# A change to a kernel

A Trainium2 kernel in Tile. Each change is traced through the code before it is run; then its result is given, and at the end why.

## The inputs

From the reference program:

~~~python
D_MODEL = 1024
BATCH = 1
SEQ = 512
DEPTH = 2
CHUNK = 128
N_MIXERS = 2
N_SGU_LAYERS = (DEPTH + 1) // 2
N_RET_LAYERS = DEPTH // 2
EPS = 1e-6
SGU_WIDTH = D_MODEL
SGU_GROUPS = 8
SGU_GROUP_DIM = SGU_WIDTH // SGU_GROUPS
RET_HEADS = 4
RET_QK_DIM = D_MODEL // RET_HEADS
RET_V_DIM = 2 * D_MODEL // RET_HEADS
RET_QK_WIDTH = RET_HEADS * RET_QK_DIM
RET_V_WIDTH = RET_HEADS * RET_V_DIM
RET_IN_WIDTH = 2 * RET_QK_WIDTH + 2 * RET_V_WIDTH
ROPE_BASE = 10000.0
FFN_HIDDEN = -(-8 * D_MODEL // (3 * 256)) * 256
kernel_name = "hybrid_sgu_retention_trunk"
_drawn_inputs = setup_inputs
def setup_inputs(seed: int = 0) -> dict:
    key = jax.random.key(seed)
    ks = jax.random.split(key, 16)
    f32 = jnp.float32
    def nrm(k, shape, scale):
        return jax.random.normal(k, shape, f32) * scale
    na, nb = N_SGU_LAYERS, N_RET_LAYERS
    x = jax.random.normal(ks[0], (BATCH, SEQ, D_MODEL), f32)
    positions = jnp.broadcast_to(jnp.arange(SEQ, dtype=jnp.int32), (BATCH, SEQ))
    return {
        "x": x,
        "positions": positions,
        "mix_norm_g": 1.0 + nrm(ks[1], (DEPTH, D_MODEL), 0.02),
        "ffn_norm_g": 1.0 + nrm(ks[2], (DEPTH, D_MODEL), 0.02),
        "final_norm_g": 1.0 + nrm(ks[3], (D_MODEL,), 0.02),
        "sgu_w_in": nrm(ks[4], (na, D_MODEL, 2 * SGU_WIDTH), D_MODEL ** -0.5),
        "sgu_w_s": nrm(ks[5], (na, SGU_GROUPS, CHUNK, CHUNK), CHUNK ** -0.5),
        "sgu_b_s": 1.0 + nrm(ks[6], (na, SGU_GROUPS, CHUNK), 0.02),
        "sgu_ln_g": 1.0 + nrm(ks[7], (na, SGU_WIDTH), 0.02),
        "sgu_ln_b": nrm(ks[8], (na, SGU_WIDTH), 0.02),
        "sgu_w_out": nrm(ks[9], (na, SGU_WIDTH, D_MODEL), SGU_WIDTH ** -0.5),
        "ret_w_in": nrm(ks[10], (nb, D_MODEL, RET_IN_WIDTH), D_MODEL ** -0.5),
        "ret_gn_g": 1.0 + nrm(ks[11], (nb, RET_V_WIDTH), 0.02),
        "ret_w_out": nrm(ks[12], (nb, RET_V_WIDTH, D_MODEL), RET_V_WIDTH ** -0.5),
        "ffn_w_gu": nrm(ks[13], (DEPTH, D_MODEL, 2 * FFN_HIDDEN), D_MODEL ** -0.5),
        "ffn_w_down": nrm(ks[14], (DEPTH, FFN_HIDDEN, D_MODEL), FFN_HIDDEN ** -0.5),
    }
def setup_inputs(seed=0):
    import zlib
    import numpy as np
    out = dict(_drawn_inputs(seed))
    spreads = {}
    factors = {'ffn_norm_g': 2.939,
     'final_norm_g': 3.003,
     'sgu_b_s': 3.881,
     'sgu_ln_g': 5.808,
     'sgu_ln_b': 6.458,
     'ret_gn_g': 7.015}
    for name, (base, spread) in spreads.items():
        noise = np.random.default_rng([zlib.crc32(name.encode()), seed]).standard_normal(out[name].shape)
        drawn = base * np.exp(spread * noise) if base else spread * noise
        out[name] = __import__('jax').numpy.asarray(drawn.astype(out[name].dtype))
    for name, factor in factors.items():
        out[name] = (out[name] * factor).astype(out[name].dtype)
    return out
~~~

## The kernel

This version passes the check below.

~~~python
from contextlib import ExitStack
import concourse.bass as bass
import concourse.tile as tile
from concourse import mybir
from concourse.masks import make_identity
from concourse._compat import with_exitstack
F32 = mybir.dt.float32
F32R = mybir.dt.float32r
I32 = mybir.dt.int32
AF = mybir.ActivationFunctionType
ALU = mybir.AluOpType
PSUM = bass.MemoryType.PSUM
P = 128
T = 512
D = 1024
NC = T // P
KD = D // P
FF = 2816
KF = FF // P
HEADS = 4
GROUPS = 8
WAKE = 5
PREP = 3
FETCH = 6
N_GEN = 22
N_RAW = 6
N_TMP = 5
EPS = 1e-6
INV2PI = 0.15915494309189535
TWOPI = 6.283185307179586
def inv2pi_parts():
    parts, rest, bit = [], INV2PI_EXACT, 14
    for _ in range(5):
        whole = rest >> (EXACT_BITS - bit)
        parts.append(float(whole) * 2.0 ** -bit)
        rest -= whole << (EXACT_BITS - bit)
        bit += 12
    return parts
EXACT_BITS = 96
INV2PI_EXACT = 0x28BE60DB9391054A7F09D5F4
class Job:
    def __init__(self, fetch=None, prep=None, run=None):
        self.fetch, self.prep, self.run = fetch, prep, run
def pipeline(jobs):
    n = len(jobs)
    weighted = [i for i, j in enumerate(jobs) if j.prep is not None]
    f = p = 0
    done = 0
    for i, job in enumerate(jobs):
        while f < len(weighted) and f < done + FETCH:
            jobs[weighted[f]].fetch()
            f += 1
        while p < len(weighted) and p < done + PREP:
            jobs[weighted[p]].prep()
            p += 1
        if job.prep is not None:
            done += 1
        job.run()
@with_exitstack
def trunk(ctx, tc, x, positions, mix_g, ffn_g, fin_g, sgu_w_in, sgu_w_s, sgu_b_s, sgu_ln_g, sgu_ln_b,
          sgu_w_out, ret_w_in, ret_gn_g, ret_w_out, ffn_w_gu, ffn_w_down, invf, decay, out):
    nc = tc.nc
    const = ctx.enter_context(tc.tile_pool(name="const", bufs=1))
    xpool = ctx.enter_context(tc.tile_pool(name="xpool", bufs=1))
    gen = ctx.enter_context(tc.tile_pool(name="gen", bufs=N_GEN))
    raws = ctx.enter_context(tc.tile_pool(name="raws", bufs=N_RAW))
    tmp = ctx.enter_context(tc.tile_pool(name="tmp", bufs=N_TMP))
    small = ctx.enter_context(tc.tile_pool(name="small", bufs=2))
    psp = ctx.enter_context(tc.tile_pool(name="psp", bufs=4, space=PSUM))
    W2 = 2 * T
    H = T // 2
    def G(name, dtype=F32, shape=(P, 2, T)):
        return gen.tile(list(shape), dtype, tag="g", name=name)
    def RAW(name, dtype=F32, shape=(P, 4, T)):
        return raws.tile(list(shape), dtype, tag="r", name=name)
    def TMP(name):
        return tmp.tile([P, T], F32, tag="t", name=name)
    def PS(name, shape=(P, 2, T)):
        return psp.tile(list(shape), F32, tag="ps", name=name)
    def f32(t):
        return t.bitcast(F32)
    jobs = []
    def captured(*fns):
        n = len(jobs)
        for fn in fns:
            fn()
        new = jobs[n:]
        del jobs[n:]
        units = []
        for j in new:
            if j.prep is not None or not units:
                units.append([j])
            else:
                units[-1].append(j)
        return units
    def merged(a, b):
        i = j = 0
        while i < len(a) or j < len(b):
            if j == len(b) or (i < len(a) and i * len(b) <= j * len(a)):
                jobs.extend(a[i])
                i += 1
            else:
                jobs.extend(b[j])
                j += 1
    def then(fn):
        jobs.append(Job(run=fn))
    late = []
    def late_one():
        if late:
            late.pop(0)()
    ident = const.tile([P, P], F32, name="ident")
    make_identity(nc, ident)
    ones = const.tile([P, P], F32, name="ones")
    nc.gpsimd.memset(ones, 1.0)
    onesr = const.tile([P, P], F32R, name="onesr")
    nc.vector.tensor_copy(onesr, ones)
    nc.scalar.activation(const.tile([P, 1], F32, name="first"), ones[:, 0:1], AF.Gelu_apprx_tanh)
    wake = PS("wake")
    for _ in range(WAKE):
        nc.tensor.matmul(wake[:, 0, 0:P], ones, ones, start=True, stop=True)
    rows_in = {}
    def load_rows(queue, name, *srcs):
        n = sum(w.shape[0] * w.shape[1] for w in srcs) // P
        rows_in[name] = const.tile([n, P], F32, name=f"{name}_rows")
        r = 0
        for w in srcs:
            k = w.shape[0] * w.shape[1] // P
            queue.dma_start(rows_in[name][r:r + k], w.rearrange("l (m p) -> (l m) p", p=P))
            r += k
    def rows_to_cols(name):
        n = rows_in[name].shape[0]
        ps = PS(f"{name}_ps")
        nc.tensor.transpose(ps[:, 0, 0:n], rows_in[name], ident[0:n, 0:n])
        cols = const.tile([P, n], F32, name=f"{name}_cols")
        nc.vector.tensor_copy(cols, ps[:, 0, 0:n])
        return lambda m: cols[:, m:m + 1]
    def fetch_tile(name, w, k0, nk, slices):
        wr = G(f"wr_{name}")
        c = 0
        for c0, n in slices:
            src = w[k0 * P:(k0 + nk) * P, c0:c0 + n].rearrange("(a p) n -> p a n", p=P)
            nc.sync.dma_start(wr[:, 0:nk, c:c + n], src)
            c += n
        return wr
    def split(src, name, nk=2, cols=None):
        wh, wl = G(f"wh_{name}", F32R), G(f"wl_{name}", F32R)
        h, l, s = wh[:, 0:nk, :], wl[:, 0:nk, :], src[:, 0:nk, :]
        if cols is None:
            nc.scalar.activation(h, s, AF.Copy)
            nc.vector.tensor_tensor(l, s, f32(h), ALU.subtract)
        else:
            for a in range(nk):
                nc.scalar.activation(h[:, a, :], s[:, a, :], AF.Copy, scale=cols[a])
                nc.vector.scalar_tensor_tensor(l[:, a, :], s[:, a, :], cols[a], f32(h[:, a, :]), ALU.mult, ALU.subtract)
        return wh, wl
    class Weights:
        def __init__(self, name, w, k0, slices, col_of=None):
            self.name, self.w, self.k0, self.slices = name, w, k0, slices
            self.cols = None if col_of is None else [col_of(k0 + a) for a in range(2)]
        def fetch(self):
            self.raw = fetch_tile(self.name, self.w, self.k0, 2, self.slices)
        def prep(self):
            self.h, self.l = split(self.raw, self.name, 2, self.cols)
    def three(o, ah, al, bh, bl, start, stop):
        nc.tensor.matmul(o, ah, bh, start=start, stop=False, skip_group_check=True)
        nc.tensor.matmul(o, ah, bl, start=False, stop=False, skip_group_check=True)
        nc.tensor.matmul(o, al, bh, start=False, stop=stop, skip_group_check=True)
    XH = xpool.tile([P, KD, T], F32R, name="XH")
    XL = xpool.tile([P, KD, T], F32R, name="XL")
    X = xpool.tile([P, NC, D], F32, name="X")
    def project_t(name, w, slices, evac, col_of=None, halves=False, mid=None):
        ws = [Weights(f"{name}_{kp}", w, 2 * kp, slices, col_of) for kp in range(KD // 2)]
        ps = []
        def run(kp, t0, t1):
            if not ps:
                ps.extend(PS(f"ps_{name}_{i}") for i in range(2))
            for m in range(4):
                o = ps[m // 2][:, m % 2, t0:t1]
                for a in range(2):
                    k = 2 * kp + a
                    sl = slice(m * P, (m + 1) * P)
                    first = k == 0 and (t1 == T)
                    three(o, ws[kp].h[:, a, sl], ws[kp].l[:, a, sl], XH[:, k, t0:t1], XL[:, k, t0:t1],
                          first, k == KD - 1)
        for kp in range(KD // 2):
            if halves:
                jobs.append(Job(ws[kp].fetch, ws[kp].prep, lambda kp=kp: run(kp, H, T)))
                if kp in (0, 2):
                    then(late_one)
            else:
                jobs.append(Job(ws[kp].fetch, ws[kp].prep, lambda kp=kp: run(kp, 0, T)))
            if mid and kp in mid:
                then(mid[kp])
        if halves:
            for kp in range(KD // 2):
                then(lambda kp=kp: run(kp, 0, H))
                if mid and ("h", kp) in mid:
                    then(mid["h", kp])
        then(lambda: evac(ps))
    def project_n(name, w, slices, evac, col_of=None):
        ws = [Weights(f"{name}_{kp}", w, 2 * kp, slices, col_of) for kp in range(KD // 2)]
        ps = []
        def run(kp):
            if not ps:
                ps.extend(PS(f"ps_{name}_{i}") for i in range(2))
            for c in range(NC):
                natural_step(ps[c // 2][:, c % 2, :], c, kp, (ws[kp].h, ws[kp].l))
        for kp in range(KD // 2):
            jobs.append(Job(ws[kp].fetch, ws[kp].prep, lambda kp=kp: run(kp)))
        then(lambda: evac(ps))
    def natural_step(o, c, kp, w):
        wh, wl = w
        for a in range(2):
            k = 2 * kp + a
            sl = slice(c * P, (c + 1) * P)
            three(o, XH[:, k, sl], XL[:, k, sl], wh[:, a, :], wl[:, a, :], k == 0, k == KD - 1)
    PRODUCTS = ("P1", "P7", "P6", "Q4", "P5", "P2", "P3")
    def seven(name, w, r0, np_, c1, c2, A, evac, mid=None):
        steps = [(s, min(2, np_ - s)) for s in range(0, np_, 2)]
        raw = {}
        parts = {}
        acc = {}
        def load(key, i, j, s, nk):
            raw[key, s] = fetch_tile(f"{name}_{key}_{s}", w, r0 + i * np_ + s, nk, ((c1, T) if j == 0 else (c2, T),))
        def fetch(p, s, nk):
            if p == "P1":
                load("b11", 0, 0, s, nk)
            elif p == "P7":
                load("b12", 0, 1, s, nk)
                load("t", 1, 1, s, nk)
            elif p == "Q4":
                load("b21", 1, 0, s, nk)
            elif p == "P2":
                load("b21", 1, 0, s, nk)
            elif p == "P3":
                load("b22", 1, 1, s, nk)
        def add(dst, other, s, nk):
            d, o = raw[dst, s][:, 0:nk, :], raw[other, s][:, 0:nk, :]
            nc.vector.tensor_tensor(d, d, o, ALU.add)
        def prep(p, s, nk):
            use = {"P1": "b11", "P7": "t", "P6": "t", "Q4": "t", "P5": "b12", "P2": "b21", "P3": "b22"}[p]
            extra = {"P7": "b12", "P6": "b11", "Q4": "b21", "P5": "b11"}.get(p)
            if extra:
                add(use, extra, s, nk)
            parts[p, s] = split(raw[use, s], f"{name}_{p}_{s}", nk)
        chain = {"P1": "X", "P7": "Y", "P6": "X", "Q4": "Y", "P5": "X", "P2": "Z", "P3": "X"}
        opens = ("P1", "P7", "P2")
        closes = ("Q4", "P2", "P3")
        def matmuls(p, s, nk, c):
            o = acc[chain[p]]
            ah, al = A(p)
            wh, wl = parts[p, s]
            cs = slice(c * P, (c + 1) * P)
            for a in range(nk):
                k = s + a
                three(o[:, c, :], ah[:, k, cs], al[:, k, cs], wh[:, a, :], wl[:, a, :],
                      p in opens and k == 0, p in closes and k == np_ - 1)
        def run(p, s, nk):
            if p in opens and s == 0:
                acc[chain[p]] = PS(f"{chain[p]}_{name}")
            last = p == PRODUCTS[-1]
            if s == 0:
                i = PRODUCTS.index(p)
                for q in PRODUCTS[i:i + 3]:
                    A(q)
            if not last:
                for c in range(2):
                    matmuls(p, s, nk, c)
            elif s + nk == np_:
                for c in range(2):
                    for s_, nk_ in steps:
                        matmuls(p, s_, nk_, c)
                    if c == 0:
                        late_one()
                        late_one()
                    evac(p, acc, c)
                return
            if s + nk == np_:
                evac(p, acc, None)
                if mid and p in mid:
                    mid[p]()
        for p in PRODUCTS:
            for s, nk in steps:
                jobs.append(Job(lambda p=p, s=s, nk=nk: fetch(p, s, nk),
                                lambda p=p, s=s, nk=nk: prep(p, s, nk),
                                lambda p=p, s=s, nk=nk: run(p, s, nk)))
    def combos(name, raw, np_):
        made = {}
        sums = {}
        def quarter(i, j):
            return raw[j][:, 0:np_, i * H:(i + 1) * H]
        def new(n, dtype=F32):
            return G(f"{name}_{n}", dtype, (P, 4, H))[:, 0:np_, :]
        def summed(n, a, b, op, dst=None):
            sums[n] = new(n) if dst is None else sums[dst]
            nc.vector.tensor_tensor(sums[n], a, b, op)
        def A(p):
            if p in made:
                return made[p]
            sign = 1.0
            if p == "P1":
                src = quarter(0, 0)
            elif p == "P7":
                summed("S3", quarter(0, 0), quarter(1, 0), ALU.subtract)
                src = sums["S3"]
            elif p == "P6":
                summed("S1", quarter(1, 0), quarter(1, 1), ALU.subtract)
                summed("S2", sums["S1"], quarter(0, 0), ALU.subtract)
                src = sums["S2"]
            elif p == "Q4":
                src = quarter(1, 1)
            elif p == "P5":
                src, sign = sums["S1"], -1.0
            elif p == "P2":
                src = quarter(0, 1)
            else:
                summed("S4", sums["S2"], quarter(0, 1), ALU.add, "S2")
                src, sign = sums["S4"], -1.0
            h, l = new(f"{p}h", F32R), new(f"{p}l", F32R)
            if sign == 1.0:
                nc.scalar.activation(h, src, AF.Copy)
                nc.vector.tensor_tensor(l, src, f32(h), ALU.subtract)
            else:
                nc.scalar.activation(h, src, AF.Copy, scale=sign)
                nc.vector.scalar_tensor_tensor(l, src, sign, f32(h), ALU.mult, ALU.subtract)
            made[p] = (h, l)
            return made[p]
        return A
    def into_x(p, acc, c):
        def plus(i, j, ps, op):
            q = X[:, 2 * i:2 * i + 2, j * T:(j + 1) * T]
            nc.vector.tensor_tensor(q, q, ps, op)
        if p == "P1":
            plus(0, 0, acc["X"], ALU.add)
        elif p == "P7":
            plus(1, 1, acc["Y"], ALU.subtract)
        elif p == "P6":
            plus(1, 0, acc["X"], ALU.add)
        elif p == "Q4":
            plus(1, 0, acc["Y"], ALU.add)
        elif p == "P5":
            plus(1, 1, acc["X"], ALU.subtract)
        elif p == "P2":
            plus(0, 0, acc["Z"], ALU.add)
        elif c == 1:
            plus(0, 1, acc["X"], ALU.subtract)
    def last_rows(name, w, k0, raws, ready):
        where = [(r, a) for r, (get, n) in enumerate(raws) for a in range(n)]
        kt = len(where)
        hl = {}
        ps = {}
        def left(r):
            if r not in hl:
                get, n = raws[r]
                h, l = RAW(f"{name}_h{r}", F32R), RAW(f"{name}_l{r}", F32R)
                for a in range(0, n, 2):
                    v = slice(a, min(a + 2, n))
                    nc.scalar.activation(h[:, v, :], get()[:, v, :], AF.Copy)
                    nc.vector.tensor_tensor(l[:, v, :], get()[:, v, :], f32(h[:, v, :]), ALU.subtract)
                hl[r] = h, l
            return hl[r]
        ws = {(kp, j): Weights(f"{name}_{kp}_{j}", w, k0 + 2 * kp, ((j * T, T),), None)
              for kp in range(kt // 2) for j in range(2)}
        def step(kp, j, c):
            if c not in ps:
                ps[c] = PS(f"ps_{name}_{c}")
            for a in range(2):
                k = 2 * kp + a
                r, i = where[k]
                h, l = left(r)
                cs = slice(c * P, (c + 1) * P)
                wt = ws[kp, j]
                three(ps[c][:, j, :], h[:, i, cs], l[:, i, cs], wt.h[:, a, :], wt.l[:, a, :], k == 0, k == kt - 1)
        n_all = kt // 2 - 2
        for kp in range(n_all):
            for j in range(2):
                t = ws[kp, j]
                jobs.append(Job(t.fetch, t.prep, lambda kp=kp, j=j: [step(kp, j, c) for c in (3, 2, 1, 0)]))
        norm = chunk_norm(name, ready)
        def chunk(c, kps, js):
            for j in js:
                for kp in kps:
                    step(kp, j, c)
        ends = list(range(n_all, kt // 2))
        for j in range(2):
            for kp in ends:
                t = ws[kp, j]
                jobs.append(Job(t.fetch, t.prep, lambda kp=kp, j=j: step(kp, j, 3)))
        then(lambda: norm(3, ps[3]))
        for c in (2, 1, 0):
            then(lambda c=c: chunk(c, ends, (0,)))
            if c < 2:
                then(late_one)
            then(lambda c=c: chunk(c, ends, (1,)))
            then(lambda c=c: norm(c, ps[c]))
        return left
    def rsqrt_cols(src, n, scale, name):
        a = small.tile([P, n], F32, tag="ra", name=f"ra_{name}")
        nc.vector.tensor_scalar(a, src, scale, EPS, ALU.mult, ALU.add)
        return rsqrt_of(a, n, name)
    def rsqrt_of(a, n, name):
        i = small.tile([P, n], I32, tag="ri", name=f"ri_{name}")
        nc.vector.tensor_scalar(i, a.bitcast(I32), 1, None, ALU.logical_shift_right)
        y = small.tile([P, n], F32, tag="ry", name=f"ry_{name}", bufs=4)
        nc.vector.tensor_scalar(y.bitcast(I32), i, -1.0, float(0x5F3759DF), ALU.mult, ALU.add)
        for s in range(3):
            t = small.tile([P, n], F32, tag="rt", name=f"rt_{name}_{s}")
            nc.vector.tensor_tensor(t, y, y, ALU.mult)
            u = small.tile([P, n], F32, tag="ru", name=f"ru_{name}_{s}")
            nc.vector.scalar_tensor_tensor(u, t, -0.5, a, ALU.mult, ALU.mult)
            z = small.tile([P, n], F32, tag="ry", name=f"ry_{name}_{s}", bufs=4)
            nc.vector.scalar_tensor_tensor(z, u, 1.5, y, ALU.add, ALU.mult)
            y = z
        return y
    def rows_of(cols, dst, name):
        ch = small.tile([P, NC], F32R, tag="ch", name=f"ch_{name}")
        nc.vector.tensor_copy(ch, cols)
        cl = small.tile([P, NC], F32R, tag="cl", name=f"cl_{name}")
        nc.vector.tensor_tensor(cl, cols, f32(ch), ALU.subtract)
        ps = PS(f"rp_{name}")
        for i, part in enumerate((ch, cl)):
            dg = tmp.tile([P, NC, P], F32R, tag="t", name=f"dg{i}_{name}")
            nc.vector.tensor_tensor(
                dg, ident[:, None, :].to_broadcast([P, NC, P]), f32(part)[:, :, None].to_broadcast([P, NC, P]), ALU.mult)
            nc.tensor.matmul(ps[:, 0, :], onesr, dg.rearrange("p c t -> p (c t)"), start=(i == 0), stop=(i == 1))
        nc.vector.tensor_copy(dst, ps[:, 0, :])
    def gain_tile(name, g):
        t = G(name, F32, (P, D))
        nc.sync.dma_start(t, g.to_broadcast([P, D]))
        return t
    def chunk_norm(name, ready):
        ss = small.tile([P, NC], F32, tag="ss", name=f"ss_{name}")
        def norm(c, ps):
            xc = X[:, c, :]
            nc.vector.tensor_tensor(xc, xc, ps.rearrange("p j n -> p (j n)"), ALU.add)
            sq = G(f"sq_{name}_{c}", F32, (P, D))
            nc.scalar.activation(sq, xc, AF.Square, accum_out=ss[:, c:c + 1])
            ready(c, norm_factor(ss[:, c:c + 1], f"{name}_{c}"))
        return norm
    def norm_factor(ss, name):
        a, root, r, u, t, z = (small.tile([P, 1], F32, tag=f"nf{i}", name=f"nf{i}_{name}") for i in range(6))
        nc.vector.tensor_scalar(a, ss, 1.0 / D, EPS, ALU.mult, ALU.add)
        nc.scalar.activation(root, a, AF.Sqrt)
        nc.vector.reciprocal(r, root)
        nc.vector.scalar_tensor_tensor(u, r, -0.5, a, ALU.mult, ALU.mult)
        nc.vector.tensor_tensor(t, u, r, ALU.mult)
        nc.vector.scalar_tensor_tensor(z, t, 1.5, r, ALU.add, ALU.mult)
        return z
    def turn(c, src, name):
        ps = PS(f"xT_{name}_{c}", (P, KD, P))
        for k in range(KD):
            nc.tensor.transpose(ps[:, k, :], src[:, k * P:(k + 1) * P], ident)
        cs = slice(c * P, (c + 1) * P)
        nc.scalar.activation(XH[:, :, cs], ps, AF.Copy)
        nc.vector.tensor_tensor(XL[:, :, cs], ps, f32(XH[:, :, cs]), ALU.subtract)
        return ps
    def normed(name, g, more=None):
        gt = []
        def ready(c, r):
            if not gt:
                gt.append(gain_tile(f"g_{name}", g))
            xs = G(f"xs_{name}_{c}", F32, (P, D))
            nc.vector.scalar_tensor_tensor(xs, X[:, c, :], r, gt[0], ALU.mult, ALU.mult)
            def turn_late():
                ps = turn(c, xs, name)
                if more is not None:
                    more(c, ps)
            late.append(turn_late)
        return ready
    ss2 = small.tile([P, NC], F32, tag="ss2", name="ss2", bufs=1)
    w_in = sgu_w_in[0]
    def load_x(c):
        for j in range(2):
            nc.sync.dma_start(X[:, c, j * T:(j + 1) * T], x[c * P:(c + 1) * P, j * T:(j + 1) * T])
    def square_in(c):
        sq = G(f"xq{c}", F32, (P, D))
        if c == 0:
            nc.vector.scalar_tensor_tensor(sq, X[:, c, :], 1.0, X[:, c, :], ALU.mult, ALU.mult, accum_out=ss2[:, c:c + 1])
        else:
            nc.scalar.activation(sq, X[:, c, :], AF.Square, accum_out=ss2[:, c:c + 1])
    load_rows(nc.gpsimd, "mix0", mix_g[0:1])
    load_x(0)
    v0w = [None] * NC
    wr = G("wr_v0_0")
    for a in range(2):
        nc.sync.dma_start(wr[:, a, :], w_in[a * P:(a + 1) * P, D:D + T])
    mix0_col = rows_to_cols("mix0")
    turn(0, X[:, 0, :], "in")
    vps = [PS(f"ps_v0_{i}") for i in range(2)]
    for i in range(NC):
        if i > 0:
            wr = fetch_tile(f"v0_{i}", w_in, 2 * i, 2, ((D, T),))
        if i + 1 < NC:
            load_x(i + 1)
        v0w[i] = split(wr, f"v0_{i}", 2, [mix0_col(2 * i + a) for a in range(2)])
        for c in range(i):
            natural_step(vps[c // 2][:, c % 2, :], c, i, v0w[i])
        for kp in range(i + 1):
            natural_step(vps[i // 2][:, i % 2, :], i, kp, v0w[kp])
        square_in(i)
        if i + 1 < NC:
            turn(i + 1, X[:, i + 1, :], "in")
    rc = rsqrt_cols(ss2, NC, 1.0 / D, "n0")
    v = [[None, None] for _ in range(2)]
    st = [small.tile([P, 2, nc.vector.BN_STATS_DIM], F32, tag=f"bn{c}", name=f"bn{c}", bufs=1) for c in range(NC)]
    def activate_v(j, ps):
        for i in range(2):
            v[i][j] = G(f"v{i}_{j}")
            for a in range(2):
                c = 2 * i + a
                nc.scalar.activation(v[i][j][:, a, :], ps[i][:, a, :], AF.Gelu_apprx_tanh, scale=rc[:, c:c + 1])
                nc.vector.bn_stats(st[c][:, j, :], v[i][j][:, a, :])
    activate_v(0, vps)
    load_rows(nc.gpsimd, "gains", ret_gn_g, sgu_ln_g, sgu_ln_b)
    gain_col = rows_to_cols("gains")
    def gn_col(m):
        return gain_col(m)
    def lng_col(g):
        return gain_col(16 + g)
    def lnb_col(g):
        return gain_col(24 + g)
    wst = G("wst", F32, (P, GROUPS, P))
    add_b = G("add_b", F32, (P, GROUPS, P))
    wsn = G("wsn", F32, (P, GROUPS, P))
    nc.sync.dma_start(wsn, sgu_w_s[0].rearrange("g t s -> t g s"))
    nc.sync.dma_start(add_b, sgu_b_s.to_broadcast([1, GROUPS, P]).rearrange("l g t -> l (g t)").to_broadcast([P, GROUPS * P]).rearrange("p (g t) -> p g t", t=P)
                      if False else sgu_b_s.rearrange("l g t -> l (g t)").to_broadcast([P, GROUPS * P]))
    R = G("R0")[:, 0, :]
    def prepare_mix():
        ps = PS("wsT", (P, GROUPS, P))
        for g in range(GROUPS):
            nc.tensor.transpose(ps[:, g, :], wsn[:, g, :], ident)
        nc.vector.tensor_copy(wst, ps)
        nc.gpsimd.affine_select(
            out=wst, in_=wst, compare_op=ALU.is_ge, fill=0.0, base=0,
            pattern=[[0, GROUPS], [1, P]], channel_multiplier=-1)
    def prepare_bias():
        ps = PS("rowsum", (P, GROUPS, P))
        for j in range(2):
            nc.tensor.matmul(ps[:, 4 * j:4 * j + 4, :], ones, wst[:, 4 * j:4 * j + 4, :], start=True, stop=True)
        for g in range(GROUPS):
            nc.vector.scalar_tensor_tensor(add_b[:, g, :], ps[:, g, :], lnb_col(g), add_b[:, g, :], ALU.mult, ALU.add)
    def normalize_v():
        mv = small.tile([P, NC, 2], F32, tag="mv", name="mv", bufs=1)
        for c in range(NC):
            nc.vector.bn_aggr(mv[:, c, :], st[c].rearrange("p j s -> p (j s)"))
        rs = rsqrt_cols(mv[:, :, 1], NC, 1.0, "ln")
        for j in range(2):
            for c in range(NC):
                vc = v[c // 2][j][:, c % 2, :]
                nc.vector.tensor_scalar(vc, vc, mv[:, c, 0:1], rs[:, c:c + 1], ALU.subtract, ALU.mult)
    def after_v1(ps):
        rows_of(rc, R, "n0")
        activate_v(1, ps)
        normalize_v()
        prepare_mix()
    project_n("v1", w_in, ((D + T, T),), after_v1, mix0_col)
    mx = [None] * KD
    yraw = [None, None]
    def gate_u(j, ps):
        yraw[j] = RAW(f"y{j}")
        for i in range(4):
            g = 4 * j + i
            t = TMP(f"ur{g}")
            nc.vector.tensor_tensor(t, ps[i // 2][:, i % 2, :], R, ALU.mult)
            u = TMP(f"u{g}")
            nc.scalar.activation(u, t, AF.Gelu_apprx_tanh)
            nc.vector.tensor_tensor(yraw[j][:, i, :], u, mx[g // 2][:, g % 2, :], ALU.mult)
    def mix(j):
        for i in range(4):
            g = 4 * j + i
            if i % 2 == 0:
                ps = PS(f"mix{g}")
                mx[g // 2] = G(f"mx{g}")
            for c in range(NC):
                nc.tensor.matmul(ps[:, i % 2, c * P:(c + 1) * P], v[c // 2][j][:, c % 2, i * P:(i + 1) * P], wst[:, g, :],
                                 start=True, stop=True)
            nc.vector.scalar_tensor_tensor(
                mx[g // 2][:, g % 2, :].rearrange("p (c t) -> p c t", t=P), ps[:, i % 2, :].rearrange("p (c t) -> p c t", t=P),
                lng_col(g), add_b[:, None, g, :].to_broadcast([P, NC, P]), ALU.mult, ALU.add)
    def after_u0(ps):
        prepare_bias()
        mix(0)
        gate_u(0, ps)
    def after_u1(ps):
        mix(1)
        gate_u(1, ps)
    project_t("u0", w_in, ((0, T),), after_u0, mix0_col)
    project_t("u1", w_in, ((T, T),), after_u1, mix0_col)
    last_rows("so", sgu_w_out[0], 0, [(lambda j=j: yraw[j], 4) for j in range(2)], normed("f0", ffn_g[0:1]))
    cos_t = [None]
    sin_t = [None]
    CS = const.tile([P, 2, T], F32, name="CS")
    def rotary_tables():
        pos = tmp.tile([P, T], I32, tag="t", name="pos")
        nc.sync.dma_start(pos, positions.to_broadcast([P, T]))
        inv = const.tile([P, 1], F32, name="inv")
        nc.sync.dma_start(inv, invf)
        posf = TMP("posf")
        nc.vector.tensor_copy(posf, pos)
        ang = TMP("ang")
        nc.vector.tensor_scalar(ang, posf, inv, None, ALU.mult)
        ahl = G("ahl")
        ah, al = ahl[:, 0, :], ahl[:, 1, :]
        nc.vector.tensor_copy(ah.bitcast(F32R), ang)
        nc.vector.tensor_tensor(al, ang, ah, ALU.subtract)
        yield
        parts = inv2pi_parts()
        n_terms = [0]
        def frac(t, o):
            n_terms[0] += 1
            n = tmp.tile([P, T], I32, tag="t", name=f"turn{n_terms[0]}")
            nc.vector.tensor_copy(n, t)
            nc.vector.tensor_tensor(o, t, n, ALU.subtract)
            return o
        def times(t, part, plus=None):
            n_terms[0] += 1
            o = TMP(f"turns{n_terms[0]}")
            if plus is None:
                nc.vector.tensor_scalar(o, t, part, None, ALU.mult)
            else:
                nc.vector.scalar_tensor_tensor(o, t, part, plus, ALU.mult, ALU.add)
            return o
        low = times(ah, parts[4])
        low = times(al, parts[3], low)
        low = times(ah, parts[3], low)
        total = G("turns")[:, 0, :]
        nc.vector.scalar_tensor_tensor(total, al, parts[2], low, ALU.mult, ALU.add)
        yield
        for t, part in ((ah, parts[2]), (al, parts[1]), (ah, parts[1]), (al, parts[0]), (ah, parts[0])):
            f = times(t, part)
            f = frac(f, TMP(f"frac{n_terms[0]}"))
            s = TMP(f"sum{n_terms[0]}")
            nc.vector.tensor_tensor(s, total, f, ALU.add)
            frac(s, total)
            yield
        quarter = TMP("quarter")
        nc.vector.tensor_scalar(quarter, total, 0.25, None, ALU.add)
        quarter = frac(quarter, TMP("quarter_turns"))
        nc.scalar.activation(CS[:, 1, :], total, AF.Sin, scale=TWOPI)
        nc.scalar.activation(CS[:, 0, :], quarter, AF.Sin, scale=TWOPI)
    def feed_forward(l, ready, extra=None):
        w = ffn_w_gu[l]
        hraw = [[None, None] for _ in range(3)]
        def where(k):
            seg = min(k // 8, 2)
            return seg, (k - 8 * seg) // 4, k % 4
        def group(j):
            def evac(ps):
                if extra is not None:
                    extra(j)
                sl = G(f"silu{l}_{j}")
                nc.scalar.activation(sl, ps[0], AF.Silu)
                seg, half, pos = where(2 * j)
                if pos == 0:
                    hraw[seg][half] = RAW(f"h{l}_{seg}_{half}")
                nc.vector.tensor_tensor(hraw[seg][half][:, pos:pos + 2, :], sl, ps[1], ALU.mult)
            project_t(f"gu{l}_{j}", w, ((j * 2 * P, 2 * P), (FF + j * 2 * P, 2 * P)), evac, halves=(j == 0))
        def down(i):
            seven(f"dn{l}_{i}", ffn_w_down[l], 8 * i, 4, 0, T, A[i], into_x)
        A = [combos(f"h{l}_{i}", hraw[i], 4) for i in range(2)]
        for j in range(4):
            group(j)
        for i, js in ((0, range(4, 8)), (1, range(8, 11))):
            then(lambda i=i: A[i]("P1"))
            merged(captured(*(lambda j=j: group(j) for j in js)), captured(lambda: down(i)))
        last_rows(f"dn{l}_2", ffn_w_down[l], 16, [(lambda: hraw[2][0], 4), (lambda: hraw[2][1], 2)], ready)
    rsum = {}
    SH = {}
    XR = [None, None]
    def retention_in(c, ps):
        if XR[0] is None:
            for j in range(2):
                XR[j] = RAW(f"xr{j}")
        cs = slice(c * P, (c + 1) * P)
        for j in range(2):
            nc.scalar.activation(XR[j][:, :, cs], ps[:, 4 * j:4 * j + 4, :], AF.Copy)
    rotary = rotary_tables()
    feed_forward(0, normed("r", mix_g[1:2], retention_in), lambda j: next(rotary, None))
    def xA():
        made = {}
        def q(T_, i, j):
            return T_[:, 4 * j:4 * j + 4, i * H:(i + 1) * H]
        def qr(i, j):
            return XR[j][:, :, i * H:(i + 1) * H]
        def pair(n, src, sign):
            hl = RAW(f"x{n}", F32R, (P, 2, 4, H))
            h, l = hl[:, 0], hl[:, 1]
            nc.scalar.activation(h, src, AF.Copy, scale=sign)
            nc.vector.scalar_tensor_tensor(l, src, sign, f32(h), ALU.mult, ALU.subtract)
            return h, l
        s1 = []
        def A(p):
            if p in made:
                return made[p]
            if p in ("P1", "P2", "Q4"):
                i, j = {"P1": (0, 0), "P2": (0, 1), "Q4": (1, 1)}[p]
                made[p] = q(XH, i, j), q(XL, i, j)
            elif p == "P7":
                s3 = G("xS3", F32, (P, 4, H))
                nc.vector.tensor_tensor(s3, qr(0, 0), qr(1, 0), ALU.subtract)
                made[p] = pair(p, s3, 1.0)
            elif p == "P5":
                s1.append(G("xS1", F32, (P, 4, H)))
                nc.vector.tensor_tensor(s1[0], qr(1, 0), qr(1, 1), ALU.subtract)
                made[p] = pair(p, s1[0], -1.0)
            elif p == "P6":
                A("P5")
                nc.vector.tensor_tensor(s1[0], s1[0], qr(0, 0), ALU.subtract)
                made[p] = pair(p, s1[0], 1.0)
            else:
                A("P6")
                nc.vector.tensor_tensor(s1[0], s1[0], qr(0, 1), ALU.add)
                made[p] = pair(p, s1[0], -1.0)
            return made[p]
        return A
    xparts = xA()
    rw = ret_w_in[0]
    zraw = [[None, None] for _ in range(2)]
    def rotate(ps, name):
        cb = CS[:, 0:1, :].to_broadcast([P, 2, T])
        sb = CS[:, 1:2, :].to_broadcast([P, 2, T])
        tc_, ts_ = G(f"tc_{name}"), G(f"ts_{name}")
        nc.vector.tensor_tensor(tc_, ps, cb, ALU.mult)
        nc.vector.tensor_tensor(ts_, ps, sb, ALU.mult)
        nc.vector.tensor_tensor(tc_[:, 0, :], tc_[:, 0, :], ts_[:, 1, :], ALU.subtract)
        nc.vector.tensor_tensor(tc_[:, 1, :], tc_[:, 1, :], ts_[:, 0, :], ALU.add)
        h, l = G(f"{name}h", F32R), G(f"{name}l", F32R)
        nc.scalar.activation(h, tc_, AF.Copy)
        nc.vector.tensor_tensor(l, tc_, f32(h), ALU.subtract)
        return h, l
    OFF = (0, 512, 896, 1152)
    def head(hd):
        st_ = {}
        def after_qk(ps):
            dec = TMP(f"dec{hd}")
            nc.sync.dma_start(dec, decay[hd])
            qh, ql = rotate(ps[0], f"q{hd}")
            kh, kl = rotate(ps[1], f"k{hd}")
            st_["qk"] = dec, qh, ql, kh, kl
            st_["s"] = [const.tile([P, 5 * H], F32R, tag=n, name=f"{n}{hd}") for n in ("sh", "sl")]
        def scores(i):
            dec, qh, ql, kh, kl = st_["qk"]
            sh, sl = st_["s"]
            t0, n = i * P, T - i * P
            if i % 2 == 0:
                st_["sc"] = PS(f"sc{hd}_{i}")
            o = st_["sc"][:, i % 2, 0:n]
            ss_ = slice(i * P, (i + 1) * P)
            for d in range(2):
                three(o, kh[:, d, ss_], kl[:, d, ss_], qh[:, d, t0:T], ql[:, d, t0:T], d == 0, d == 1)
            s = TMP(f"s{hd}_{i}")
            nc.vector.tensor_tensor(s[:, 0:n], o, dec[:, 0:n], ALU.mult)
            h, l = sh[:, OFF[i]:OFF[i] + n], sl[:, OFF[i]:OFF[i] + n]
            nc.scalar.activation(h, s[:, 0:n], AF.Copy)
            nc.vector.tensor_tensor(l, s[:, 0:n], f32(h), ALU.subtract)
        def evac(p, acc, c):
            if p == "P1":
                st_["s1"] = G(f"s1_{hd}")
                nc.scalar.activation(st_["s1"], acc["X"], AF.Copy)
            elif p == "P7":
                st_["y7"] = G(f"y7_{hd}")
                nc.scalar.activation(st_["y7"], acc["Y"], AF.Copy)
            elif p == "P6":
                st_["u2"] = G(f"u2_{hd}")
                nc.scalar.activation(st_["u2"], acc["X"], AF.Copy)
            elif p in ("Q4", "P2"):
                i = 1 if p == "Q4" else 0
                r = st_["u2" if i else "s1"]
                nc.vector.tensor_tensor(r, r, acc["Y" if i else "Z"], ALU.add)
                h, l = G(f"vh{hd}_{i}", F32R), G(f"vl{hd}_{i}", F32R)
                nc.scalar.activation(h, r, AF.Copy)
                nc.vector.tensor_tensor(l, r, f32(h), ALU.subtract)
                st_["v", i] = h, l
            elif p == "P5":
                nc.vector.tensor_tensor(st_["y7"], st_["y7"], acc["X"], ALU.add)
                st_["g", 1] = G(f"sg{hd}_1")
                nc.scalar.activation(st_["g", 1], st_["y7"], AF.Silu, scale=-1.0)
            else:
                if c == 0:
                    st_["g", 0] = G(f"sg{hd}_0")
                nc.scalar.activation(st_["g", 0][:, c, :], acc["X"][:, c, :], AF.Silu, scale=-1.0)
        def values():
            sh, sl = st_["s"]
            ss = small.tile([P, NC], F32, tag="oss", name=f"oss{hd}")
            o = [None, None]
            for i in (1, 0):
                o = PS(f"pv{hd}_{i}")
                for a in (1, 0):
                    t = 2 * i + a
                    for b in range(t + 1):
                        vh, vl = st_["v", b // 2]
                        c0 = OFF[b] + (t - b) * P
                        three(o[:, a, :], sh[:, c0:c0 + P], sl[:, c0:c0 + P], vh[:, b % 2, :], vl[:, b % 2, :], b == 0, b == t)
                    sq = TMP(f"osq{hd}_{t}")
                    nc.scalar.activation(sq, o[:, a, :], AF.Square, accum_out=ss[:, t:t + 1])
                ro = rsqrt_cols(ss[:, 2 * i:2 * i + 2], 2, 1.0 / T, f"o{hd}_{i}")
                for a in range(2):
                    g = st_["g", i][:, a, :]
                    nc.vector.scalar_tensor_tensor(g, o[:, a, :], ro[:, a:a + 1], g, ALU.mult, ALU.mult)
        def turn_z():
            zr = zraw[hd // 2]
            zr[hd % 2] = RAW(f"z{hd}")
            for i in (1, 0):
                ps = PS(f"zT{hd}_{i}", (P, 4, H))
                for m in range(4):
                    for a in range(2):
                        nc.tensor.transpose(ps[:, m, a * P:(a + 1) * P], st_["g", i][:, a, m * P:(m + 1) * P], ident)
                for m in range(4):
                    nc.scalar.activation(zr[hd % 2][:, m, i * H:(i + 1) * H], ps[:, m, :], AF.Copy, scale=gn_col(4 * hd + m))
        def first(mid):
            project_t(f"qk{hd}", rw, ((hd * 256, 256), (D + hd * 256, 256)), after_qk, halves=(hd == 0), mid=mid)
        def second(mid=None):
            seven(f"vg{hd}", rw, 0, 4, 2 * D + hd * T, 4 * D + hd * T, xparts, evac,
                  {"P6": lambda: (scores(0), scores(1)), "Q4": lambda: (scores(2), scores(3)), **(mid or {})})
            if hd < 3:
                then(values)
        return first, second, turn_z, values
    outA = combos("z0", zraw[0], 4)
    heads = [head(hd) for hd in range(HEADS)]
    for hd, (first, second, turn_z, values) in enumerate(heads):
        if hd == 0:
            first({3: lambda: xparts("P5"), ("h", 0): lambda: xparts("P7"), ("h", 1): lambda: xparts("P6"),
                   ("h", 3): lambda: xparts("P3")})
        else:
            first({2: heads[hd - 1][2]} if hd < 3 else None)
        if hd == 3:
            second({"P2": heads[2][2]})
        else:
            second()
    seven("ro0", ret_w_out[0], 0, 4, 0, T, outA, into_x, {"P7": heads[3][3], "P2": heads[3][2]})
    last_rows("ro1", ret_w_out[0], 8, [(lambda j=j: zraw[1][j], 4) for j in range(2)], normed("f1", ffn_g[1:2]))
    fin = []
    def finish(c, r):
        if not fin:
            fin.append(gain_tile("g_fin", fin_g[None, :]))
        o = G(f"o{c}", F32, (P, D))
        nc.vector.scalar_tensor_tensor(o, X[:, c, :], r, fin[0], ALU.mult, ALU.mult)
        nc.sync.dma_start(out[c * P:(c + 1) * P, :], o)
    feed_forward(1, finish)
    pipeline(jobs)
_INS = ["x", "positions", "mix_norm_g", "ffn_norm_g", "final_norm_g", "sgu_w_in", "sgu_w_s", "sgu_b_s", "sgu_ln_g",
        "sgu_ln_b", "sgu_w_out", "ret_w_in", "ret_gn_g", "ret_w_out", "ffn_w_gu", "ffn_w_down"]
def _constants():
    import numpy as np
    half = 128
    invf = (1.0 / (10000.0 ** (np.arange(half) / half))).astype(np.float32).reshape(half, 1)
    log_gamma = np.log1p(-(2.0 ** (-5.0 - np.arange(HEADS)))).astype(np.float32).astype(np.float64)
    diff = (np.arange(T)[None, :] - np.arange(P)[:, None]).astype(np.float64)
    table = np.where(diff >= 0, np.exp(log_gamma[:, None, None] * np.maximum(diff, 0.0)), 0.0) / 16.0
    return {"invf": invf, "decay": table.astype(np.float32)}
def kernel(**inputs):
    import numpy as np
    import concourse.bacc as bacc
    from concourse.bass_utils import run_bass_kernel_spmd
    nc = bacc.Bacc("TRN2", target_bir_lowering=False, num_devices=1, dynamic_dma_scratch_size=2048)
    arrays = {n: np.ascontiguousarray(inputs[n]) for n in _INS}
    arrays["x"] = arrays["x"].reshape(T, D)
    arrays |= _constants()
    arrays = {f"in_{n}": a for n, a in arrays.items()}
    args = [nc.dram_tensor(n, a.shape, mybir.dt.from_np(a.dtype), kind="ExternalInput").ap() for n, a in arrays.items()]
    args.append(nc.dram_tensor("out_0", (T, D), F32, kind="ExternalOutput").ap())
    with tile.TileContext(nc, schedule_with_timeline_sim=True) as tc:
        trunk(tc, *args)
    r = run_bass_kernel_spmd(nc, [arrays], core_ids=[0])
    return np.asarray(r.results[0]["out_0"]).reshape(1, T, D)
~~~

## The check

Each version is built for the chip and then run in the instruction-level simulator with its race detector on. The run must end, and the outputs must be finite and agree with the reference within bounds. A version can fail by a data race, a semaphore race, a deadlock, NaN or inf, wrong values, a read of memory that it has not written, or a refusal by the build. The simulator fills memory that was never written with NaN and refuses most reads of bytes that still belong to an earlier tile. Tile gives a tile its slot at its first write; tiles of one tag take their slots in the order in which the code first writes them, while other ready work may be reordered; a deadlock over slots is found when the kernel is built.

## Change 1, to the kernel above

~~~diff
--- before.py
+++ after.py
@@ -215,16 +215,27 @@
             sl = slice(c * P, (c + 1) * P)
             three(o, XH[:, k, sl], XL[:, k, sl], wh[:, a, :], wl[:, a, :], k == 0, k == KD - 1)
     PRODUCTS = ("P1", "P7", "P6", "Q4", "P5", "P2", "P3")
-    def seven(name, w, r0, np_, c1, c2, A, evac, mid=None):
+    def seven(name, w, r0, np_, c1, c2, A, evac, mid=None, dma_sums=False):
         steps = [(s, min(2, np_ - s)) for s in range(0, np_, 2)]
         raw = {}
         parts = {}
         acc = {}
         def load(key, i, j, s, nk):
             raw[key, s] = fetch_tile(f"{name}_{key}_{s}", w, r0 + i * np_ + s, nk, ((c1, T) if j == 0 else (c2, T),))
+        def onto(key, i, j, s, nk):
+            c0 = c1 if j == 0 else c2
+            k0 = r0 + i * np_ + s
+            src = w[k0 * P:(k0 + nk) * P, c0:c0 + T].rearrange("(a p) n -> p a n", p=P)
+            nc.gpsimd.dma_start(raw[key, s][:, 0:nk, :], src, accum_op=ALU.add)
         def fetch(p, s, nk):
             if p == "P1":
                 load("b11", 0, 0, s, nk)
+            elif p == "P7" and dma_sums:
+                load("t", 1, 1, s, nk)
+                onto("t", 0, 1, s, nk)
+            elif p == "P5" and dma_sums:
+                load("b12", 0, 1, s, nk)
+                onto("b12", 0, 0, s, nk)
             elif p == "P7":
                 load("b12", 0, 1, s, nk)
                 load("t", 1, 1, s, nk)
@@ -240,7 +251,7 @@
         def prep(p, s, nk):
             use = {"P1": "b11", "P7": "t", "P6": "t", "Q4": "t", "P5": "b12", "P2": "b21", "P3": "b22"}[p]
             extra = {"P7": "b12", "P6": "b11", "Q4": "b21", "P5": "b11"}.get(p)
-            if extra:
+            if extra and not (dma_sums and p in ("P7", "P5")):
                 add(use, extra, s, nk)
             parts[p, s] = split(raw[use, s], f"{name}_{p}_{s}", nk)
         chain = {"P1": "X", "P7": "Y", "P6": "X", "Q4": "Y", "P5": "X", "P2": "Z", "P3": "X"}
@@ -344,7 +355,7 @@
             plus(0, 0, acc["Z"], ALU.add)
         elif c == 1:
             plus(0, 1, acc["X"], ALU.subtract)
-    def last_rows(name, w, k0, raws, ready):
+    def last_rows(name, w, k0, raws, ready, mid=None):
         where = [(r, a) for r, (get, n) in enumerate(raws) for a in range(n)]
         kt = len(where)
         hl = {}
@@ -376,6 +387,8 @@
             for j in range(2):
                 t = ws[kp, j]
                 jobs.append(Job(t.fetch, t.prep, lambda kp=kp, j=j: [step(kp, j, c) for c in (3, 2, 1, 0)]))
+                if mid and 2 * kp + j in mid:
+                    then(mid[2 * kp + j])
         norm = chunk_norm(name, ready)
         def chunk(c, kps, js):
             for j in js:
@@ -812,7 +825,7 @@
             project_t(f"qk{hd}", rw, ((hd * 256, 256), (D + hd * 256, 256)), after_qk, halves=(hd == 0), mid=mid)
         def second(mid=None):
             seven(f"vg{hd}", rw, 0, 4, 2 * D + hd * T, 4 * D + hd * T, xparts, evac,
-                  {"P6": lambda: (scores(0), scores(1)), "Q4": lambda: (scores(2), scores(3)), **(mid or {})})
+                  {"Q4": lambda: (scores(0), scores(1)), "P5": lambda: (scores(2), scores(3)), **(mid or {})}, dma_sums=True)
             if hd < 3:
                 then(values)
         return first, second, turn_z, values
@@ -823,12 +836,9 @@
             first({3: lambda: xparts("P5"), ("h", 0): lambda: xparts("P7"), ("h", 1): lambda: xparts("P6"),
                    ("h", 3): lambda: xparts("P3")})
         else:
-            first({2: heads[hd - 1][2]} if hd < 3 else None)
-        if hd == 3:
-            second({"P2": heads[2][2]})
-        else:
-            second()
-    seven("ro0", ret_w_out[0], 0, 4, 0, T, outA, into_x, {"P7": heads[3][3], "P2": heads[3][2]})
+            first({2: heads[hd - 1][2]})
+        second()
+    seven("ro0", ret_w_out[0], 0, 4, 0, T, outA, into_x, {"P7": heads[3][3], "P2": heads[3][2]}, dma_sums=True)
     last_rows("ro1", ret_w_out[0], 8, [(lambda j=j: zraw[1][j], 4) for j in range(2)], normed("f1", ffn_g[1:2]))
     fin = []
     def finish(c, r):
~~~

### Trace

1. The hunks, in order.
- `seven` gains `dma_sums` and `onto`, a GpSimd DMA with `accum_op=ALU.add` into `raw[key, s][:, 0:nk, :]` (pool `gen`, tag "g"). P7 fetches "t" plus an accumulate; P5 fetches "b12" plus an accumulate.
- `prep` skips the VectorE `add` for P7 and P5.
- `last_rows` gains `mid`; no caller passes it.
- In `vg{hd}`, `scores(0), scores(1)` move from P6 to Q4, `scores(2), scores(3)` from Q4 to P5; `dma_sums=True`.
- `turn_z` of head 2 moves from P2 of `vg3` to kp=2 of `qk3`; `ro0` gets `dma_sums=True`.

2. Values. Before: t = B22, plus b12 = B12 at P7; at P5 b12 = B12 + B11. After: `load("t", 1, 1)` gives B22 and `onto("t", 0, 1)` uses `c0 = c2`, `k0 = r0 + s`, which is B12. `load("b12", 0, 1)` gives B12, `onto("b12", 0, 0)` uses `c1`, `k0 = r0 + s`, which is B11. For `vg0`, s=2: rows 256:512, columns 4096:4608 onto rows 768:1024 of the same columns. P6 still adds raw b11, Q4 still adds b21; `split` leaves raw b11 unchanged. The fp32 sums equal the old ones.

3. Legality of `onto`. The Trainium skill, "DMA: Bandwidth & Descriptors", states that accumulation during a DMA is SWDGE only, so `nc.gpsimd` is the right queue. Both sides are F32, and the destination [128, 2, 512] names each element once. That gives 256 runs of 2 KiB, 16 per engine. Is `dynamic_dma_scratch_size=2048` enough for those descriptors? The Trainium skill does not say what that size admits, so the question stays open.

4. Ordering of `onto`. The same page warns that an accumulating DMA must wait for any other access to the same bytes. `load` writes `wr[:, 0:nk, 0:512]` of the same Tile tile first, and `onto` then writes it, so Tile draws a write-after-write edge. `split` reads the tile after both. No byte is accumulated onto unwritten memory, since nk = 2 and all 512 columns are loaded.

5. Moved reads. `scores` needs `st_["qk"]`, set by `after_qk` before `second`. `values` runs after P3, so `sh`/`sl` are complete. `turn_z` of head 2 reads `st_["g", i]` after `values` of head 2, emitted by `then(values)` before `first` of head 3. `zraw[1][0]` is first read in `ro1`. All writers precede their readers.

6. PSUM, 4 slots of tag "ps". In `vg`: X and Y are open. At the end of Q4, `evac` reads Y for the last time, then `sc{hd}_0` is written: X and sc are live. At the end of P5: `sc{hd}_2` with X. Z opens at P2 and its readers come before P3. At most 3 live. In `qk3` at kp=2: two projection tiles plus `zT2_1` and `zT2_0` make 4; zT tiles are released by ScalarE copies into `z2`.

7. Does `z2` find a `raws` slot at that point? N_RAW = 6. During the heads, `xparts` caches xP5, xP7, xP6 and xP3, each a RAW tile, read by every `vg` up to `vg3`. XR0 is last read by `xparts("P6")` in `qk0`, at ("h", 1), XR1 by `xparts("P3")`, at ("h", 3), and then both are free. The `h0_*` and `dn0_2` tiles end with the first feed-forward. So the count is:
- after `qk0`: 4 live;
- `z0`, written at kp=2 of `qk1`: 5; it is read by `outA` in `ro0`;
- `z1`, written at kp=2 of `qk2`: 6; also read in `ro0`;
- `z2` needs a seventh slot.

8. The old placement explains the count. At the end of P2 of `vg3`, the matmuls of P7, P6 and P5 had been emitted, so xP7, xP6 and xP5 could be released and `z2` took one of those slots. After the change `z2` is written at kp=2 of `qk3`, before any `vg3` product. The earliest release is xP7, after the P7 matmuls of `vg3`. So `z2`'s first write waits on later code. That is a deadlock only if P7 of `vg3` depends on something held by the stalled `turn_z`.

9. PSUM along that chain. `turn_z` writes `zT2_1` then `zT2_0`; both are read only by the copies into `z2`, which are stalled, so both stay held. Program order of first writes on "ps": `ps_qk3_0`, `ps_qk3_1`, `zT2_1`, `zT2_0`, `X_vg3`, `Y_vg3`. All 4 slots are full after the zT pair. kp=3 of `qk3` writes existing tiles; `rotate` in `after_qk` reads them on VectorE and frees both. `X_vg3` and `Y_vg3` take those two. P1 and P7 can run if the scheduler moves ScalarE work past the stalled copies, which it may do for ready work. After P7's matmuls xP7 frees and `z2` proceeds. PSUM alone does not close the cycle.

10. Tag "g", 22 slots, along the same chain. Held until P7 of `vg3` completes, with `z2` stalled:
- `sg2_0`, `sg2_1`: released by the zT transposes, which need no `z2`; 0.
- `q3h`, `q3l`, `k3h`, `k3l`: held until P5; 4. `tc_`/`ts_` are transient.
- The allocation order matters. With FETCH = 6 and PREP = 3, by the run of P7 s=2 (job 3 of `vg3`), fetches for jobs up to 8 and preps up to 5 are written first.
- Raw: b11 ×2, t ×2, b21 ×2 (Q4), b12 s=0 (P5, job 8): 7.
- Parts: P7 s=2, P6 s=0, P6 s=2: 6, plus P7 s=0 until its matmuls finish.
- `s1_3`: 1.
The total is 4 + 7 + 6 + 1 = 18, or 20 with P7 s=0. Parts for P7 s=2 are written earlier still, so the chain fits in 22.

11. Other RAW writes before P7 of `vg3`: `A(q)` returns cached entries, so none stand behind `z2` in the tag order. `tmp`: `dec3` holds one of 5, and the `osq` and `s` tiles of head 2 are released. The stall resolves, provided ScalarE `split` copies and `rotate` copies are ordered ahead of the `z2` copies; none of them depends on `z2`.

12. Peak of "g" later in `vg`, since q/k now live to P5. At the end of Q4 s=2 (job 7): q/k 4; s1, y7, u2 3, with vh1, vl1 2 more (u2 then frees); fetches to job 12: b12 s=2, b21 ×2, b22 s=0 give 4, while b11 and t are spent by the preps so far; preps to job 9: P5 ×2 give 4, Q4 s=2 gives 2. About 19 to 20. At the end of P5: q/k 4, s1, vh1, vl1, y7, sg1 5, raw b21/b22 3, parts 6: 18. In `ro0` at P7, head 3 holds v 4 and g 2 plus combos and weights; b12 is loaded later than before, so the peak does not grow there.

13. Weighing. The sums, moved reads and the accumulate's ordering close. The seventh RAW tile stalls `z2` until P7 of `vg3`; steps 9 to 11 find no cycle when ready work passes it, though the scheduler has only two PSUM slots and little "g" room there, so a build-time deadlock is the main danger. The riskiest new access is `onto`, closed by the preceding `load` into the same tile; the small descriptor scratch is a second, open risk. The forecast is a pass, narrowly, with deadlock next.

Verdict before the run: it passes the check (chance of passing: 52 in 100).

### Result

The version passed the check.

## Why change 1 passed

A near version deadlocked:

~~~text
DeadlockException: Deadlock detected!
Tile zT3_1_6630 (needed by I-6631, InstMatmult from kernel.py::821) is waiting for a slot of tag 'ps' of pool 'psp' (bufs=4); all of that tag's slots are held by ps_ro1_0_6616, ps_ro1_1_6609, ps_ro1_2_6602, ps_ro1_3_6589.
If the tiles on a line above must be live at the same time, raise bufs= for their tag or give some of them another tag.
  line 876, in kernel: with tile.TileContext(nc, schedule_with_timeline_sim=True) as tc:
~~~

From that version to this one:

~~~diff
--- before.py
+++ after.py
@@ -827,5 +827,6 @@
             seven(f"vg{hd}", rw, 0, 4, 2 * D + hd * T, 4 * D + hd * T, xparts, evac,
                   {"Q4": lambda: (scores(0), scores(1)), "P5": lambda: (scores(2), scores(3)), **(mid or {})}, dma_sums=True)
-            then(values)
+            if hd < 3:
+                then(values)
         return first, second, turn_z, values
     outA = combos("z0", zraw[0], 4)
@@ -835,13 +836,9 @@
             first({3: lambda: xparts("P5"), ("h", 0): lambda: xparts("P7"), ("h", 1): lambda: xparts("P6"),
                    ("h", 3): lambda: xparts("P3")})
-        elif hd < 3:
+        else:
             first({2: heads[hd - 1][2]})
-        else:
-            then(lambda: outA("P1"))
-            merged(captured(lambda: first({2: heads[2][2]})),
-                   captured(lambda: seven("ro0", ret_w_out[0], 0, 4, 0, T, outA, into_x, dma_sums=True)))
         second()
-    last_rows("ro1", ret_w_out[0], 8, [(lambda j=j: zraw[1][j], 4) for j in range(2)], normed("f1", ffn_g[1:2]),
-              {0: heads[3][2]})
+    seven("ro0", ret_w_out[0], 0, 4, 0, T, outA, into_x, {"P7": heads[3][3], "P2": heads[3][2]}, dma_sums=True)
+    last_rows("ro1", ret_w_out[0], 8, [(lambda j=j: zraw[1][j], 4) for j in range(2)], normed("f1", ffn_g[1:2]))
     fin = []
     def finish(c, r):
~~~

The tightest spot is the move to `first({2: heads[hd - 1][2]})` for head 3. `z2` needs a seventh `raws` slot while xP5, xP7, xP6, xP3, `z0` and `z1` hold all six, and its two zT tiles hold two of the four "ps" slots meanwhile. It clears because `rotate` frees `ps_qk3_0` and `ps_qk3_1` without needing `z2`. X and Y of `vg3` take those slots, and the P7 matmuls release xP7.

The rule comes from the code and the message: a tile may wait for a slot only if some holder of that tag can be released without it. The near version broke it with `{0: heads[3][2]}` in `last_rows("ro1", ...)`. Job 0 runs `step` for c = 3, 2, 1, 0 and opens four `ps_ro1_*` tiles, the four holders the message names. They are released only in `norm`, after the steps for kp = 2, 3, which read `zraw[1][1]`. That tile is `z3`, filled from `zT3_1`, which waits for a fifth slot. The build finds the cycle, so no program results.

The passing version keeps `"P2": heads[3][2]` in `ro0`. There Y ended at Q4 and Z is read just before, so X plus two zT tiles fit. How `onto` behaves on a chip is not run.

The trace in hindsight. The forecast was right. Steps 7 to 9 hold against the code: `z2` stalls on a seventh RAW slot, and the chain to P7 of `vg3` stays free.

Step 10 has the look-ahead right (fetches to job 8, preps to job 5) but counts too many: both b11 tiles are last read by the P6 preps, jobs 4 and 5, so they are not held until P7 completes. The raw count is 5, and the total is 16, or 18 with P7 s=0.

Step 12 counts too many at the end of Q4 s=2: its items give 19, but b12 s=2 is spent by the prep of job 9, so at most 18 are live. At the end of P5 the total of 18 stands, but the three raw tiles are b22 ×2 and the first fetch of the next stage; both b21 tiles are spent by the preps of jobs 10 and 11.

Step 3's descriptor-scratch doubt is settled for the build and simulator only. `turn_z` of head 3 at P2 of `ro0` went unchecked.

To carry over. When a step that allocates PSUM or pool tiles is moved inside another stage, count the slots of that tag held at the new point. Then check whether any holder is released only after reading what the moved step produces.
